# A change to a kernel

A Trainium2 kernel in raw Bass. Each change is traced through the code before it is run; then its result is given, and at the end why.

## The inputs

From the reference program:

~~~python
D_MODEL = 2048
BATCH = 1
SEQ = 256
DEPTH = 1
MEM_LEN = 256
CHUNK = 64
EPS = 1e-6
GLA_HEADS = 4
GLA_DK = D_MODEL // 16
GLA_DV = D_MODEL // 8
GLA_QK = GLA_HEADS * GLA_DK
GLA_V = GLA_HEADS * GLA_DV
GLA_RANK = 16
GLA_TAU = 16.0
GDN_HEADS = 8
GDN_DK = D_MODEL // 16
GDN_DV = D_MODEL // 16
GDN_QK = GDN_HEADS * GDN_DK
GDN_V = GDN_HEADS * GDN_DV
CONV_W = 4
XA_HEADS = 4
XA_DH = D_MODEL // 8
XA_W = XA_HEADS * XA_DH
N_BRANCH = 3
D_FF = ((8 * D_MODEL // 3 + 255) // 256) * 256
IN_SIZES = (GLA_QK, GLA_QK, GLA_V, GLA_RANK, GLA_V,
            2 * GDN_QK + GDN_V, GDN_HEADS, GDN_HEADS, GDN_V,
            XA_W, N_BRANCH * D_MODEL)
W_IN_COLS = sum(IN_SIZES)
kernel_name = "hybrid_gla_gdn_memxattn_macaron"
_drawn_inputs = setup_inputs
def setup_inputs(seed: int = 0) -> dict:
    key = jax.random.key(seed)
    ks = iter(list(jax.random.split(key, 40)))
    L = DEPTH
    def dense(shape, fan_in):
        return jax.random.normal(next(ks), shape, jnp.float32) * (fan_in ** -0.5)
    def gain(n):
        return 1.0 + 0.02 * jax.random.normal(next(ks), (L, n), jnp.float32)
    x = jax.random.normal(next(ks), (BATCH, SEQ, D_MODEL), jnp.float32)
    mem = jax.random.normal(next(ks), (BATCH, MEM_LEN, D_MODEL), jnp.float32)
    dt = jnp.exp(jax.random.uniform(next(ks), (L, GDN_HEADS), jnp.float32,
                                    jnp.log(1e-3), jnp.log(1e-1)))
    gdn_dt_bias = dt + jnp.log(-jnp.expm1(-dt))
    gdn_a_log = jnp.log(jax.random.uniform(next(ks), (L, GDN_HEADS), jnp.float32, 1.0, 16.0))
    return {
        "x": x,
        "mem": mem,
        "n_ffn1_pre": gain(D_MODEL),
        "w_ffn1_gu": dense((L, D_MODEL, 2 * D_FF), D_MODEL),
        "w_ffn1_down": dense((L, D_FF, D_MODEL), D_FF),
        "n_ffn1_post": gain(D_MODEL),
        "n_mix_pre": gain(D_MODEL),
        "w_in": dense((L, D_MODEL, W_IN_COLS), D_MODEL),
        "gla_w_lr2": dense((L, GLA_RANK, GLA_QK), GLA_RANK),
        "gla_b_lr": 0.1 * jax.random.normal(next(ks), (L, GLA_QK), jnp.float32),
        "gla_norm": gain(GLA_DV),
        "gdn_conv": dense((L, CONV_W, 2 * GDN_QK + GDN_V), CONV_W),
        "gdn_a_log": gdn_a_log,
        "gdn_dt_bias": gdn_dt_bias,
        "gdn_norm": gain(GDN_DV),
        "mem_norm": gain(D_MODEL),
        "w_mem_kv": dense((L, D_MODEL, 2 * XA_W), D_MODEL),
        "w_up_gla": dense((L, GLA_V, D_MODEL), GLA_V),
        "w_up_gdn": dense((L, GDN_V, D_MODEL), GDN_V),
        "w_up_xa": dense((L, XA_W, D_MODEL), XA_W),
        "w_out": dense((L, D_MODEL, D_MODEL), D_MODEL),
        "n_mix_post": gain(D_MODEL),
        "n_ffn2_pre": gain(D_MODEL),
        "w_ffn2_gu": dense((L, D_MODEL, 2 * D_FF), D_MODEL),
        "w_ffn2_down": dense((L, D_FF, D_MODEL), D_FF),
        "n_ffn2_post": gain(D_MODEL),
    }
def setup_inputs(seed=0):
    import zlib
    import numpy as np
    out = dict(_drawn_inputs(seed))
    spreads = {}
    factors = {'n_ffn1_pre': 2.868,
     'n_ffn1_post': 4.085,
     'gla_norm': 132.684,
     'gdn_norm': 132.445,
     'mem_norm': 29.717,
     'n_mix_post': 3.944,
     'n_ffn2_pre': 18.825,
     'n_ffn2_post': 93.76,
     'gla_b_lr': 2.807}
    for name, (base, spread) in spreads.items():
        noise = np.random.default_rng([zlib.crc32(name.encode()), seed]).standard_normal(out[name].shape)
        drawn = base * np.exp(spread * noise) if base else spread * noise
        out[name] = __import__('jax').numpy.asarray(drawn.astype(out[name].dtype))
    for name, factor in factors.items():
        out[name] = (out[name] * factor).astype(out[name].dtype)
    return out
~~~

## The kernel

This version passes the check below. Parts that the changes do not touch are left out, as marked.

~~~python
import math
import concourse.bass as bass
from concourse import mybir
from contextlib import ExitStack
D = 2048
SEQ = 256
P = 128
NT = SEQ // P
D_FF = ((8 * D // 3 + 255) // 256) * 256
CW = 512
UK = 2
RING = 4
LOOK = RING
EPS = 1e-6
GLA_H, GLA_DK, GLA_DV = 4, D // 16, D // 8
# ... lines 16 to 18 left out
GLA_QK, GLA_V, RANK = GLA_H * GLA_DK, GLA_H * GLA_DV, 16
# ... lines 20 to 36 left out
KT_D = D // P
KT_F = D_FF // P
KT_O = GLA_V // P
U_D, U_F, U_O = KT_D // UK, KT_F // UK, KT_O // UK
N_GU = D_FF // CW
NG = 4
# ... lines 43 to 47 left out
UB, QB = {}, {}
_u = _q = 0
for _name, _n in PHASES:
    UB[_name], QB[_name] = _u, _q
    _u += _n
# ... lines 53 to 59 stand in the diff
LOADED = 48
NORMS = [(R_X, None), (R_MEM, None), (R_D1, None), (R_H1, None), (R_OUT, 0), (R_OUT, 1), (R_H2, None), (R_D2, 0), (R_D2, 1)]
SKEW = RING
# ... lines 63 to 69 stand in the diff
    f32r = mybir.dt.float32r
# ... lines 71 to 73 left out
    AXX = mybir.AxisListType.X
    ds = bass.ds
    with ExitStack() as ctx:
        def sb(name, shape, dt=fp32):
            return ctx.enter_context(nc.sbuf_tensor(name, shape, dt))
        def overlay(*groups):
            made = {}
            most, size = 0, {fp32: 4, f32r: 4}
            for group in groups:
                total = 0
                with ExitStack() as c:
                    for name, shape, dt in group:
                        made[name] = c.enter_context(nc.sbuf_tensor(name, shape, dt))
                        n = size[dt]
                        for s in shape[1:]:
                            n *= s
                        total += -(-n // 32) * 32
                most = max(most, total)
            sb("held_" + groups[0][0][0], [P, most // 4])
            return made
        sems = {}
        def sem(name):
            if name not in sems:
                sems[name] = ctx.enter_context(nc.semaphore(name))
            return sems[name]
        def once(name):
            for of, names in ONCE.items():
                if name in names:
                    return sem(of), names.index(name) + 1
# ... lines 103 to 105 left out
        ov = overlay(
            [("act_hi", [P, KT_F, SEQ], f32r), ("act_lo", [P, KT_F, SEQ], f32r)],
            [("u_hi", [P, KT_D, SEQ], f32r), ("u_lo", [P, KT_D, SEQ], f32r),
             ("o_hi", [P, 3, KT_O, SEQ], f32r), ("o_lo", [P, 3, KT_O, SEQ], f32r),
             ("msum", [P, NT, CW], fp32), ("mtmp", [P, NT, CW], fp32)],
            [("below", [P, 2 * KT_D, SEQ], fp32), ("mkn", [P, NT, CW], fp32), ("mvn", [P, NT, CW], fp32),
             ("mkT", [P, 4, SEQ], fp32), ("wsm", [P, KT_D, 32], fp32), ("wsmh", [P, KT_D, 32], f32r),
             ("wsml", [P, KT_D, 32], f32r), ("small_T", [32, SEQ], fp32)],
            [("below_post", [P, 80, SEQ], fp32), ("post_a", [P, 2, CW], fp32)],
            [("below_lr", [P, 80, SEQ], fp32), ("lrT", [RANK, SEQ], fp32), ("lr2g", [RANK, P], fp32)],
            [("res_mix", [P, NT, D], fp32), ("post_mix", [P, D], fp32)],
            [("vec", [4 * KT_D + 4, P], fp32), ("convn", [TAPS * 24, P], fp32)])
        act_hi, act_lo, u_hi, u_lo = ov["act_hi"], ov["act_lo"], ov["u_hi"], ov["u_lo"]
        o_hi, o_lo, msum, mtmp = ov["o_hi"], ov["o_lo"], ov["msum"], ov["mtmp"]
        mkn, mvn, mkT, wsm, wsmh, wsml = (ov[k] for k in ("mkn", "mvn", "mkT", "wsm", "wsmh", "wsml"))
        small_T, vec, convn, post_a = ov["small_T"], ov["vec"], ov["convn"], ov["post_a"]
        res_mix, post_mix, lrT, lr2g = ov["res_mix"], ov["post_mix"], ov["lrT"], ov["lr2g"]
        U4 = [P, 4, P]
        ov = overlay(
            [("x_hi", [P, KT_D, SEQ], f32r), ("x_lo", [P, KT_D, SEQ], f32r)],
            [("sq", [P, 8, P], fp32), ("decT", U4, fp32), ("dec", U4, fp32), ("zb", U4, fp32),
# ... lines 127 to 137 left out
        sq, decT, dec, zb, kbn, kend, qe = (ov[k] for k in ("sq", "decT", "dec", "zb", "kbn", "kend", "qe"))
        zg, gqk, cb, xqT, ge, gq = (ov[k] for k in ("zg", "gqk", "cb", "xqT", "ge", "gq"))
        att, rg, mkh, mvh = (ov[k] for k in ("att", "rg", "mkh", "mvh"))
# ... lines 141 to 143 left out
        ov = overlay(
            [("nat", [P, NT, D], fp32), ("res", [P, 2, NT, CW], fp32)],
            [("pr", [P, 4, NT, CW], fp32), ("yr", [P, 10, SEQ], fp32)],
# ... lines 147 to 152 stand in the diff
        attnT = yr[:, 8:10, :].rearrange("p a (b c) -> p (a b) c", c=P)
# ... lines 154 to 156 left out
        state = yr[:, 3, :].rearrange("p (b c) -> p b c", c=P)
# ... lines 158 to 163 stand in the diff
        lsn = xqT[:, 0, :]
        lsl = xqT[:, 1, :]
        prob, probT = gq, ge
        ggo = gqk
        masks = sb("masks", [P, 8, P])
        ident = masks[:, 0, :]
        onesr = sb("onesr", [P, P], f32r)
        ones = onesr[:, :].bitcast(fp32)
# ... lines 172 to 175 left out
        lev = masks[:, 1:8, :]
        blk = sb("blk", [P, 6, P], mybir.dt.bfloat16)
# ... lines 178 to 185 left out
        stw = sb("stw", [P, 4, NT, GDN_H])
        gs = sb("gs", [P, 14, 2])
# ... lines 188 to 193 stand in the diff
        rsw = sb("rsw", [P, 7, NT])
        rs = sb("rs", [P, 7, NT])
        bias_c = sb("bias_c", [P, 1])
        mx = sb("mx", [P, 4, NT])
        oss = sb("oss", [P, 4])
        gss = sb("gss", [P, NT])
        junk = sb("junk", [P, CW], mybir.dt.bfloat16)
        acc = ctx.enter_context(nc.psum_tensor("acc", [P, 2, NT, CW], fp32))
        mix = ctx.enter_context(nc.psum_tensor("mix", [P, 4, CW], fp32))
        def m4(b):
            return mix[:, b, :].rearrange("p (u n) -> p u n", n=P)
        def m2(b):
            return mix[:, b, :].rearrange("p (u n) -> p u n", n=SEQ)
# ... lines 207 to 223 left out
        def at(base, i, per, j):
# ... lines 225 to 240 stand in the diff
        def _(sp):
            def load(n, j, pieces):
# ... lines 243 to 245 left out
                col, left = 0, LOADED
# ... lines 247 to 312 left out
        def _(pl):
# ... lines 314 to 327 left out
            rows = lambda v: v.rearrange("o (k p) -> (o k) p", p=P)
# ... lines 329 to 339 left out
            for l in range(7):
                m = 1 << l
                nb = P // (2 * m)
                for h in range(2):
                    part = lev[:, l, :].rearrange("p (b h m) -> p b h m", h=2, m=m)[:, :, h, :]
                    first = (1 - h) * m
# ... lines 346 to 349 left out
            for l in range(1, 7):
                m = 1 << l
                same = blk[:, l - 1, :].rearrange("p (b m) -> p b m", m=m)
# ... lines 353 to 359 stand in the diff
                             (alog[:, :], a["gdn_a_log"].broadcast_to([P, GDN_H])),
                             (dtb[:, :], a["gdn_dt_bias"].broadcast_to([P, GDN_H]))):
                pl.dma_start(dst, src).then_inc(sem("small_in"), 16)
# ... lines 363 to 373 left out
            def fetch(c):
# ... lines 375 to 379 left out
                pl.dma_start(post_a[:, c % 2], a["n_ffn1_post"][:, c * CW:(c + 1) * CW].broadcast_to([P, CW])).then_inc(sem(f"res_in{c % 2}"), 16)
            def fetch_block(b, post):
                pl.dma_start(block_post[b][:, :], post.broadcast_to([P, D])).then_inc(sem("post_in"), 16)
# ... lines 383 to 385 left out
            pl.engine_nop().then_inc(sem("act_lo"), 1)
# ... lines 387 to 393 stand in the diff
                pl.dma_start(res[:, c % 2], mem_v[:, :, c * CW:(c + 1) * CW]).then_inc(sem(f"mem_in{c % 2}"), 16)
# ... lines 395 to 406 left out
            pl.dma_start(wsm[:, :, 0:RANK], w_all[:, :, IN_LR:IN_LR + RANK]).then_inc(sem("wsm_in"), 16)
            pl.dma_start(wsm[:, :, RANK:32], w_all[:, :, IN_B:IN_B + 2 * GDN_H]).then_inc(sem("wsm_in"), 16)
# ... lines 409 to 412 left out
                pl.dma_start(mv_v[:, :, i * CW:(i + 1) * CW], mvn[:, :, :]).then_inc(sem("mv_stored"), 16)
# ... lines 414 to 420 stand in the diff
                pl.dma_start(lr2g[:, :], a["gla_w_lr2"][0][:, ds(g * P, P)]).then_inc(sem("mkv_in"), 16)
                pl.memset(att[:, 0, :, :], 0.0).then_inc(sem("att_zero"), 1)
                pl.wait_ge(sem("group_consts"), g * 3 + 3)
                for dst, o in ((zbh, 10), (zbl, 12)):
                    ins = pl.tensor_tensor(dst[:, :, :].rearrange("p (h t) n -> p h t n", t=NT),
                                           tri[:, :].unsqueeze(1).unsqueeze(1).broadcast_to([P, 2, NT, P]),
# ... lines 427 to 445 stand in the diff
            rsqrt(R_OUT, t=1)
            for c in range(4):
# ... lines 448 to 454 stand in the diff
            rsqrt(R_D2, True, 1)
        @block.tensor
        def _(pe):
# ... lines 458 to 568 left out
                        pe.wait_ge(sem("act_lo"), (f + 1) * N_GU + 1)
                pe.wait_ge(sem("act_lo"), (f + 1) * N_GU)
# ... lines 571 to 621 left out
            def mixer_steps(slot, g):
# ... lines 623 to 654 left out
                    pe.wait_ge(sem("mkv_in"), g * 48 + 48)
# ... lines 656 to 670 left out
                if j == 6:
# ... lines 672 to 681 left out
                    for mt in range(2):
                        for t in range(NT):
# ... lines 684 to 703 stand in the diff
                                             start=True, stop=True)
# ... lines 705 to 714 stand in the diff
                if j == 9:
                    need("xa_lo", g + 2)
# ... lines 717 to 736 left out
                if j == 20:
                    need("pairs_ready")
                    nc.tensor.transpose(m4(3)[:, 1, :], pairs[:, 0, :], ident).then_inc(sem("pairs_turned"), 1)
                if j == 21:
# ... lines 741 to 747 stand in the diff
# ... lines 748 to 767 left out
                if j == 23:
                    need("vn_ready", g * 2 + 2)
                    for h in range(2):
                        nc.tensor.matmul(m4(2)[:, 2 * h, :], attnT[:, 2 * h, :], vnew[:, 2 * h, :], start=True, stop=True)
# ... lines 772 to 789 stand in the diff
                          QB["proj"] // 2 + g * 2 + c // 2, (lambda j: mixer_steps(j, mixed)) if mixed is not None else small_steps)
            def gate_logits(p, mixed):
# ... lines 792 to 795 left out
            def mixture(n):
                pe.wait_ge(sem("m_ready"), n + 1)
# ... lines 798 to 803 stand in the diff
                        chunk(UB[f"up{p}"] + k * U_O, k * U_O, U_O, o_hi[:, br], o_lo[:, br], k % 2,
                              QB[f"up{p}"] // 2 + k // 2, lambda j: mixture(2 * p) if j == 13 else None)
# ... lines 806 to 844 left out
        def _(ac):
# ... lines 846 to 853 left out
            def slots(n0, i, per, tasks, until=None):
                for j in range(per):
                    if until is None or j + LOOK < until:
                        split(at(n0, i, per, j), (i, n0, per), j)
                    tasks(j)
# ... lines 859 to 901 left out
            def blocks(v):
                return v.rearrange("p k (t q l) -> p (k t) q l", t=NT, l=32)
            def upper_act(n, dst):
                ac.wait_ge(sem("act_swapped"), 256 * n + 256)
# ... lines 906 to 1023 left out
            def mixer_steps(slot, g):
# ... lines 1025 to 1082 left out
                if j == 9:
                    need("gla_in")
                    act(gqk[:, 0, :], m2(3)[:, 0, :], ACT.Copy, scale=GLA_DK ** -0.5)
                    act(gqk[:, 1, :], m2(3)[:, 1, :], ACT.Copy).then_inc(sem("gqk_ready"), 1)
                if j == 10:
                    need("gla_lr")
                    act(lsl, mix[:, 3, 0:SEQ], ACT.Abs, bias=blr[:, 0:1]).then_inc(sem("lsl"), 1)
                    need("lsl", g * 2 + 1)
# ... lines 1091 to 1099 stand in the diff
                        lo = 1 if n == 0 else 0
# ... lines 1101 to 1104 left out
                if j == 19:
                    need("gla_s", g * 4 + 4)
                    act(bias_c[:, :], cb[:, 0, P - 1:P], ACT.Copy, scale=1.0 / GLA_TAU).then_inc(sem("bias_c"), 1)
# ... lines 1108 to 1121 left out
                if j == 23:
                    need("gdn_o")
                    act(osq[:, :, :], m4(2), ACT.Square).then_inc(sem("osq_ready"), 1)
                if j == 24:
# ... lines 1126 to 1129 left out
                    need("oss_ready")
# ... lines 1131 to 1154 stand in the diff
                            ac.wait_ge(sem("h_stored"), 4 * 16)
                            ac.wait_ge(t_lo, half_tiles(T_U + 4))
                        elif mixed is not None:
                            free_chunk(c, mixed)
                        take_out(at(UB["proj"], g, 4 * U_D, (c + 1) * U_D - 1), c % 2, pr[:, c], R_H1)
                slots(UB["proj"], g, 4 * U_D, tasks)
            def gate_logits(p, mixed):
# ... lines 1162 to 1167 stand in the diff
                        k = TAKE_AT.index(j)
                        if mixed is not None:
                            free_chunk(k, mixed)
                        elif k == 0:
                            ac.wait_ge(sem("m_ready"), 2 * p)
                        take_out(UB[f"gates{p}"] + (k + 1) * U_D - 1, k % 2, gates[:, k], R_H1)
                slots(UB[f"gates{p}"], 0, 6 * U_D, tasks)
            def mixture(n):
                upper(T_M + n, x_hi[:, 4 * n:4 * n + 4, :], 0, scale=0.5)
            def up(p):
                def tasks(j):
                    if j % U_O == 0:
                        k = j // U_O
                        if k == 0:
                            ac.wait_ge(acc_out[1], QB[f"gates{p}"] // 2 + 3)
                        act(gates[:, k], gates[:, k], ACT.Tanh, scale=0.5).then_inc(sem("gate_ready"), 1)
                    if j == 13:
                        mixture(2 * p)
                slots(UB[f"up{p}"], 0, 6 * U_O, tasks)
            def output():
                def tasks(j):
                    if j == 1:
                        mixture(3)
                    if j % U_D == U_D - 1 and j < 3 * U_D:
                        c = j // U_D
                        square_product(UB["out"] + j, c % 2, 1, c)
                    if j == 4 * U_D - SKEW - 1:
                        square_rows(None, 1, 0)
                    if j == 4 * U_D - 3:
                        upper_rows(1, 0, 0)
                        square_rows(UB["out"] + 4 * U_D - 1, 1, 1)
                    if j == 4 * U_D - 2:
                        upper_rows(1, 1, 0)
# ... lines 1201 to 1208 left out
            for s in range(RING):
# ... lines 1210 to 1212 left out
                act(whi[:, s], raw[:, s], ACT.Copy).then_inc(hi_ready, 1)
# ... lines 1214 to 1217 left out
                gu(0, i, False)
# ... lines 1219 to 1226 stand in the diff
            up(1)
# ... lines 1228 to 1235 left out
        def _(ve):
            tt, stt, ts = nc.vector.tensor_tensor, nc.vector.scalar_tensor_tensor, nc.vector.tensor_scalar
# ... lines 1238 to 1241 left out
            def slots(n0, i, per, tasks, until=None):
                for j in range(per):
                    tasks(j)
                    if until is None or j + LOOK < until:
                        split(at(n0, i, per, j), j)
# ... lines 1247 to 1263 left out
            def first_lower(f, c):
                rows = slice(4 * c, 4 * c + 4)
                lower((T_X, T_H2)[f] + c, x_lo[:, rows, :], x_hi[:, rows, :], c % 2, (0, 3 * KT_D)[f] + 4 * c)
            def lower_rows(f, c, t):
                v = mix[:, 2 * c:2 * c + 2, :].rearrange("p b (k s) -> p (b k) s", s=SEQ)
                rows, gain = slice(t * P, (t + 1) * P), (0, 3 * KT_D)[f] + 4 * c
# ... lines 1270 to 1342 left out
                ins.then_inc(sem("act_turned"), 1)
# ... lines 1344 to 1347 left out
                   ALU.subtract).then_inc(sem("act_lo"), 1)
# ... lines 1349 to 1362 left out
            def down(f):
                n0, q = UB[f"down{f + 1}"], QB[f"down{f + 1}"] // 2
                def tasks(j):
                    if j == 0 and i == 0:
                        turn(f, (f + 1) * N_GU - 1, q)
                    if j == 9 and i == 0:
                        lower_act((f + 1) * N_GU - 1, act_lo[:, KT_F - 4:KT_F, :], act_hi[:, KT_F - 4:KT_F, :])
                    if f == 0 and i == 0 and j == 3:
                        ve.wait_ge(sem("vecT_ready"), 3)
                    if f == 0 and i == 0 and j in (3, 8, 13, 18):
                        c = (j - 3) // 5
                        rows = slice(4 * c, 4 * c + 4)
                        lower(T_MEM + c, x_lo[:, rows, :], x_hi[:, rows, :], c % 2, 2 * KT_D + 4 * c)
                    if f == 0 and i == 0 and j == 19:
                        norm_sum(R_MEM)
                    if j % U_F == U_F - 1 and (f, i, j) != (1, 1, 2 * U_F - 1):
                        take_product(at(n0, i, 2 * U_F, j), j // U_F, 2 * f, 2 * i + j // U_F)
                for i in range(2):
                    slots(n0, i, 2 * U_F, tasks, 2 * U_F if (f, i) == (1, 1) else None)
            def memory():
                def tasks(j):
                    if j == 0:
                        norm_sum(R_D1)
                    if j in (1, 3, 5, 7):
                        residual(0, R_D1, (j - 1) // 2)
                    if j in (3, 5, 7, 9):
                        c = (j - 3) // 2
                        rows = slice(4 * c, 4 * c + 4)
                        lower(T_U + c, u_lo[:, rows, :], u_hi[:, rows, :], c % 2, KT_D + 4 * c)
                    if j == 11:
                        norm_sum(R_H1)
                    if j == SPLIT_SMALL:
                        ve.wait_ge(*once("wsm_hi"))
                        tt(wsml[:, :, :], wsm[:, :, :], wsmh[:, :, :].bitcast(fp32), ALU.subtract).then_inc(once("wsm_lo")[0], 1)
                slots(UB["mem"], 0, 4 * U_D, tasks)
            def small_steps(j):
# ... lines 1399 to 1403 left out
                if j == 4:
# ... lines 1405 to 1410 left out
                    nc.vector.tensor_copy(ghr[:, :, :], st[:, 0]).then_inc(once("g_hi")[0], 1)
# ... lines 1412 to 1414 left out
                    ve.wait_ge(*once("g_lo"))
                if j == 8:
                    ve.wait_ge(*once("exp_g"))
                    nc.vector.tensor_copy(st[:, 1].rearrange("p t h -> p (t h)"), mix[:, 2, 0:16]).then_inc(once("g_out")[0], 1)
                    ve.wait_ge(*once("g_out"))
                    ve.wait_ge(*once("beta"))
                    tt(stw[:, 0], mix[:, 2, 16:32].rearrange("p (t h) -> p t h", t=NT), st[:, 1], ALU.subtract).then_inc(once("g_rest")[0], 1)
# ... lines 1422 to 1427 stand in the diff
                    return
                need = lambda name, n=None: ve.wait_ge(sem(name), g + 1 if n is None else n)
# ... lines 1430 to 1481 left out
                if j == 6:
# ... lines 1483 to 1488 left out
                    tt(attnT, m4(0), decT[:, :, :], ALU.mult).then_inc(sem("l_ready"), 1)
                    need("qexp_ready")
                    tt(qe[:, :, :], conv[:, 0:2, P:2 * P], qe[:, :, :], ALU.mult).then_inc(sem("qe_ready"), 1)
                for n in range(4):
                    if j == 13 + 2 * n:
                        need("gla_s", g * 4 + n + 1)
                        if n == 0:
# ... lines 1496 to 1523 stand in the diff
                if j == 10:
                    need("lsl", g * 2 + 1)
                    ts(lsn, mix[:, 3, 0:SEQ], blr[:, 0:1], 0.0, ALU.add, ALU.min).then_inc(sem("lsn_ready"), 1)
# ... lines 1527 to 1534 left out
                for n in range(4):
# ... lines 1536 to 1552 left out
                    if j == 12 + 2 * n:
# ... lines 1554 to 1556 left out
                        for li, l in levels:
                            e, q_, k_ = ge[:, li, :], gqk[:, 0, :], gqk[:, 1, :]
                            tt(part(gq[:, li, :], 0, l, 0), part(k_, 0, l, 0), part(e, 0, l, 0), ALU.mult)
                            tt(part(gq[:, li, :], 0, l, 1), part(q_, 1, l, 1), part(e, 1, l, 1), ALU.mult)
# ... lines 1561 to 1566 stand in the diff
                    need("pairs_turned")
                    tt(att1, m4(3)[:, 1, :], tri[:, :], ALU.mult).then_inc(sem("att_upper"), 1)
                    need("att_upper")
                    tt(att[:, 1], att[:, 1], own, ALU.add).then_inc(sem("att_sum"), 1)
                    need("gxe_ready")
                    tt(gq[:, 0, 0:P], gqk[:, 0, P:2 * P], ge[:, 0, 0:P], ALU.mult)
                    tt(gq[:, 0, P:2 * P], gqk[:, 1, 0:P], ge[:, 0, P:2 * P], ALU.mult).then_inc(sem("gx_ready"), 1)
# ... lines 1574 to 1585 left out
                if j == 25:
# ... lines 1587 to 1590 left out
                    ins.then_inc(sem("ggo_ready"), 1)
                    need("orn_ready")
                    need("zg_ready")
                    for h in range(2):
                        for t in range(NT):
# ... lines 1596 to 1612 stand in the diff
            def up(p):
                def tasks(j):
                    if j % U_O == U_O - 1:
                        k = j // U_O
                        n, br = 2 * p + k // 3, k % 3
# ... lines 1618 to 1631 left out
            def output():
                def tasks(j):
                    if j == 1:
                        mixture(3)
                    if j % U_D == U_D - 1 and j < 3 * U_D:
                        take_product(UB["out"] + j, j // U_D % 2, 1, j // U_D)
                    if j == 4 * U_D - SKEW:
                        take_rows(None, 1, 0)
                        norm_sum(R_OUT, 0)
                    if j == 4 * U_D - 3:
                        residual_rows(1, 0, 0)
                        residual_rows(1, 0, 1)
                    if j == 4 * U_D - 2:
                        lower_rows(1, 0, 0)
                        take_rows(UB["out"] + 4 * U_D - 1, 1, 1)
                        norm_sum(R_OUT, 1)
                    if j == 4 * U_D - 1:
                        lower_rows(1, 1, 0)
                        residual_rows(1, 1, 0)
                slots(UB["out"], 0, 4 * U_D, tasks)
            ve.wait_ge(sem("vecT_ready"), 1)
            for s in range(RING):
# ... lines 1654 to 1656 left out
                tt(wlo[:, s], raw[:, s], whi[:, s].bitcast(fp32), ALU.subtract).then_inc(lo_ready, 1)
# ... lines 1658 to 1661 left out
                gu(0, i, False)
# ... lines 1663 to 1670 stand in the diff
            up(1)
# ... lines 1672 to 1711 left out
~~~

## The check

Each version is built for the chip and then run in the instruction-level simulator with its race detector on. The run must end, and the outputs must be finite and agree with the reference within bounds. A version can fail by a data race, a semaphore race, a deadlock, NaN or inf, wrong values, a read of memory that it has not written, or a refusal by the build. The simulator fills memory that was never written with NaN and refuses most reads of bytes that still belong to an earlier tile.

## Change 1, to the kernel above

~~~diff
--- before.py
+++ after.py
@@ -53,7 +53,11 @@
     _q += CHUNKS[_name]
 N_UNITS = _u
 SPLIT_SUMS = 27
-STEP_AT = ([0, 1, None, 2, 3, SPLIT_SUMS, 4, 5, None] + list(range(6, 26)) + [None, 26] + 32 * [None])
+OUT_AT, LAST_OUT_AT = 11, 42
+SUBST = 28
+STEP_AT = ([0, 1, None, 2, 3, SPLIT_SUMS, 4, 5, None] + list(range(6, 14)) + [SUBST] + list(range(14, 26)) + 32 * [None])
+BLOCK = 16
+LEVELS = (4, 5, 6)
 TAKE_AT = [U_D - 1, 2 * U_D - 1, STEP_AT.index(22) + 2, 4 * U_D - 1, 5 * U_D - 1, 6 * U_D - 1]
 T_X, T_MEM, T_U, T_M, T_H2 = 0, 4, 8, 12, 16
 R_X, R_MEM, R_D1, R_H1, R_OUT, R_H2, R_D2 = range(7)
@@ -63,7 +67,7 @@
 SPLIT_SMALL = 20
 ONCE = {"act_once": ("wsm_hi", "small_T_ready", "small_out", "tanh_b", "lrT_ready", "softplus", "exp_g", "exp_rest"),
         "pe_once": ("small_done", "small_rows", "lrT_done", "gsum_done"),
-        "dve_once": ("wsm_lo", "beta", "a_bias", "softplus_sum", "logdecay", "g_hi", "g_lo", "g_out", "g_rest", "neg_beta")}
+        "dve_once": ("wsm_lo", "beta", "a_bias", "softplus_sum", "logdecay", "g_hi", "g_lo", "g_out", "g_rest", "neg_beta", "eye")}
 LOG_SCALE = -0.5 * math.log(GDN_D)
 def hybrid_layer(nc, a, out, h_dram, mk_dram, mv_dram):
     fp32 = mybir.dt.float32
@@ -147,6 +151,8 @@
             [("gates", [P, 6, NT, CW], fp32)])
         nat, res, pr, yr, gates = (ov[k] for k in ("nat", "res", "pr", "yr", "gates"))
         turned, swapped = nat[:, 0, D // 2:D], nat[:, 1, D // 2:D]
+        o_turned, o_swapped = (v[:, :, :].rearrange("p t n -> p (t n)") for v in (msum, mtmp))
+        o_blocks = o_swapped.rearrange("p (q b l) -> p b q l", q=4, l=32)
         conv = yr[:, 0:6, :]
         rn = yr[:, 6:10, :].rearrange("p a b -> p (a b)")
         lmat = yr[:, 6:8, :].rearrange("p a (b c) -> p (a b) c", c=P)
@@ -158,6 +164,10 @@
         xinv, tinv, xleft = sq[:, 0:4, :], sq[:, 4:6, :], sq[:, 6:8, :]
         lleft = [mkh[:, 0, :], mkh[:, 1, :]] + [t[:, 2 * i:2 * i + 2, :].rearrange("p u n -> p (u n)")
                                                 for t in (dec, decT) for i in range(2)]
+        rows_of = sq[:, :, :].rearrange("p a n -> p (a n)")
+        lrow = rows_of.rearrange("p (r u c) -> p r u c", u=4, c=BLOCK)
+        xcol = mkh[:, 0, 0:4 * BLOCK].rearrange("p (u r) -> p u r", r=BLOCK)
+        term = mkh[:, 0, 4 * BLOCK:8 * BLOCK].rearrange("p (u r) -> p u r", r=BLOCK)
         def halves(v, l, h):
             return v.rearrange("p u (b h m) -> p u b h m", h=2, m=1 << l)[:, :, :, h, :]
         osq, og = decT, dec
@@ -188,6 +198,7 @@
         cwg = sb("cwg", [P, TAPS * 3, 2])
         blr = sb("blr", [P, 1])
         cst = sb("cst", [P, 2])
+        eye = sb("eye", [P, BLOCK])
         halfn = sb("halfn", [P, NT])
         ssp = sb("ssp", [P, 7, NT, 4])
         ssum = sb("ssum", [P, 7, NT])
@@ -225,16 +236,17 @@
             return base + i * per + j
         def norm_at(k, t=None):
             return NORMS.index((k, t)) + 1
-        def swap_quarters(n):
-            pl = nc.gpsimd
-            pl.wait_ge(sem("act_turned"), n + 1)
-            pl.wait_ge(sem("act_lo"), n + 1)
+        def swap_quarters(dst, src, done):
             for j in range(4):
                 for q in range(4):
-                    pl.dma_start(swapped[32 * j:32 * j + 32, q * 256:(q + 1) * 256],
-                                 turned[32 * q:32 * q + 32, j * 256:(j + 1) * 256]).then_inc(sem("act_swapped"), 16)
+                    nc.gpsimd.dma_start(dst[32 * j:32 * j + 32, q * 256:(q + 1) * 256],
+                                        src[32 * q:32 * q + 32, j * 256:(j + 1) * 256]).then_inc(done, 16)
+        def swap_act(n):
+            nc.gpsimd.wait_ge(sem("act_turned"), n + 1)
+            nc.gpsimd.wait_ge(sem("act_lo"), n + 1)
+            swap_quarters(swapped, turned, sem("act_swapped"))
         def groups_done(eng, count):
-            for name in ("gdn_lo", "gla_lo", "xa_lo"):
+            for name in ("out_turned", "xa_lo"):
                 eng.wait_ge(sem(name), count + 1)
         block = ctx.enter_context(nc.Block())
         @block.sync
@@ -353,7 +365,7 @@
                 select(same, ALU.is_ge, 0.0, 0, [[-m, P // m], [0, m]], 1)
                 select(same, ALU.is_ge, 0.0, m - 1, [[m, P // m], [0, m]], -1)
             pl.engine_nop().then_inc(sem("all_consts"), 1)
-            for name in ("gdn_lo", "gla_lo", "xa_lo"):
+            for name in ("out_turned", "xa_lo"):
                 pl.engine_nop().then_inc(sem(name), 1)
             for dst, src in ((gnorm[:, :], a["gla_norm"].broadcast_to([P, GLA_DV])),
                              (dnorm[:, :], a["gdn_norm"].broadcast_to([P, GDN_D])),
@@ -387,7 +399,7 @@
             for c in range(4):
                 if c == 2:
                     for n in range(N_GU):
-                        swap_quarters(n)
+                        swap_act(n)
                 if c >= 2:
                     pl.wait_ge(t_done, T_MEM + c - 1)
                     pl.wait_ge(sem("squared"), 8 * R_MEM + 2 * (c - 1))
@@ -414,7 +426,12 @@
             pl.wait_ge(sem("mk_stored"), 2 * 16)
             pl.wait_ge(sem("mv_stored"), 2 * 16)
             pl.wait_ge(unit_used, UB["proj"])
-            with pl.Fori(0, NG) as g:
+            def swap_out(g):
+                pl.wait_ge(sem("out_turned"), g + 2)
+                if g:
+                    pl.wait_ge(sem("out_lo"), g)
+                swap_quarters(o_swapped, o_turned, sem("out_swapped"))
+            for g in range(NG):
                 groups_done(pl, g)
                 pl.dma_start(mkh[:, :, :], mk_v[:, ds(g * 2, 2), :]).then_inc(sem("mkv_in"), 16)
                 pl.dma_start(mvh[:, :, :], mv_v[:, :, ds(g * 256, 256)]).then_inc(sem("mkv_in"), 16)
@@ -427,19 +444,27 @@
                                            gs[:, o:o + NT, :].rearrange("p t h -> p h t").unsqueeze(3).broadcast_to([P, 2, NT, P]),
                                            ALU.mult)
                 ins.then_inc(sem("grhs_ready"), 1)
+                if g:
+                    swap_out(g - 1)
                 pl.wait_ge(sem("silu_zr"), g + 1)
                 zg4 = zg[:, :, :].rearrange("p t (h n) -> p (t h) n", h=2)
                 pl.tensor_tensor(zg4, zg4, dnorm[:, :].unsqueeze(1).broadcast_to([P, 4, P]), ALU.mult).then_inc(sem("zg_ready"), 1)
                 pl.tensor_tensor(rg[:, :, :], rg[:, :, :], gnorm[:, :].unsqueeze(1).broadcast_to([P, NT, 256]),
                                  ALU.mult).then_inc(sem("rg_ready"), 1)
                 pl.wait_ge(sem("l_ready"), g + 1)
-                for l in range(1, 7):
+                pl.wait_ge(sem("mkv_in"), g * 48 + 48)
+                spare = [mk_dram[g * 256 + 4 * o:g * 256 + 4 * o + 4, :].rearrange("a b -> (a b)") for o in range(P // BLOCK)]
+                for o in range(P // BLOCK):
+                    rows = slice(o * BLOCK, (o + 1) * BLOCK)
+                    pl.dma_start(spare[o].rearrange("(r u c) -> r u c", u=4, c=BLOCK), lmat[rows, :, rows]).then_inc(sem("blocks_out"), 16)
+                for i, l in enumerate(LEVELS):
                     dst, src = lleft[l - 1].rearrange("p (u b m) -> p u b m", u=4, m=1 << l), halves(lmat, l, 0)
-                    if l == 1:
-                        one = ones[:, 0:P // 2].rearrange("p (b m) -> p b m", m=1 << l).unsqueeze(1)
-                        pl.tensor_tensor(dst, src, one.broadcast_to([P, 4, P // 4, 2]), ALU.mult).then_inc(sem("lleft_ready"), 1)
-                    else:
-                        pl.tensor_copy(dst, src).then_inc(sem("lleft_ready"), 1)
+                    pl.tensor_copy(dst, src).then_inc(sem("lleft_ready"), 1)
+                pl.wait_ge(sem("blocks_out"), (g + 1) * (P // BLOCK) * 16)
+                for o in range(P // BLOCK):
+                    pl.dma_start(rows_of[o * BLOCK:(o + 1) * BLOCK, :],
+                                 spare[o].unsqueeze(0).broadcast_to([BLOCK, 4 * BLOCK * BLOCK])).then_inc(sem("blocks_in"), 16)
+            swap_out(NG - 1)
             pl.wait_ge(unit_used, UB["up1"])
             fetch_block(1, a["n_mix_post"])
             rsqrt(R_OUT, t=0)
@@ -448,7 +473,7 @@
                 store_h(1, c)
             rsqrt(R_H2)
             for n in range(N_GU, 2 * N_GU):
-                swap_quarters(n)
+                swap_act(n)
             pl.wait_ge(unit_used, UB["down2"])
             fetch_block(2, a["n_ffn2_post"])
             rsqrt(R_D2, True, 0)
@@ -684,20 +709,16 @@
                             ins = nc.tensor.transpose(m2(3)[:, mt, t * P:(t + 1) * P], prob[:, t, mt * P:(mt + 1) * P], ident)
                     ins.then_inc(sem("xa_pT"), 1)
                 if j == 7:
-                    need("l_ready")
-                    for u in range(4):
-                        ins = nc.tensor.transpose(m4(0)[:, u, :], lmat[:, u, :], ident)
-                    ins.then_inc(sem("ux_done"), 1)
                     need("probT_ready")
                     for b in range(2):
                         for mt in range(2):
                             ins = nc.tensor.matmul(m2(3)[:, b, :], mvh[:, mt, b * P:(b + 1) * P], probT[:, mt, :],
                                                    start=mt == 0, stop=mt == 1)
                     ins.then_inc(sem("xa_o"), 1)
-                for l in range(1, 7):
+                for i, l in enumerate(LEVELS):
                     if j == 6 + 2 * l:
-                        need("xt_ready", g * 6 + l)
-                        need("lleft_ready", g * 6 + l)
+                        need("xt_ready", g * 3 + i + 1)
+                        need("lleft_ready", g * 3 + i + 1)
                         for h in range(2):
                             two = slice(2 * h, 2 * h + 2)
                             nc.tensor.matmul(m4(0)[:, h, :], lleft[l - 1][:, h * P:(h + 1) * P], halves(xinv[:, two, :], l, 1),
@@ -705,10 +726,10 @@
                             ins = nc.tensor.transpose(m4(2)[:, h, :], xleft[:, h, :], ident)
                         ins.then_inc(sem("ux_done"), 1)
                     if j == 7 + 2 * l:
-                        if l == 1:
+                        if i == 0:
                             need("kb_ready")
-                        need("z_ready", g * 7 + l + 1)
-                        need("tinv_ready", g * 6 + l)
+                        need("z_ready", g * 3 + i + 1)
+                        need("tinv_ready", g * 3 + i + 1)
                         for h in range(2):
                             ins = nc.tensor.matmul(m4(1)[:, h, :], tinv[:, h, :], zb[:, h, :], start=True, stop=True)
                         ins.then_inc(sem("xz_done"), 1)
@@ -741,7 +762,7 @@
                     need("gx_ready")
                     nc.tensor.matmul(mix[:, 3, 0:P], gq[:, 0, P:2 * P], gq[:, 0, 0:P], start=True, stop=True).then_inc(sem("gla_x"), 1)
                 if j == 20:
-                    need("x_ready", g * 7 + 7)
+                    need("x_ready", g * 4 + 4)
                     for h in range(2):
                         nc.tensor.matmul(m4(0)[:, h, :], xinv[:, 2 * h, :], vb[:, 2 * h, :], start=True, stop=True)
                         ins = nc.tensor.matmul(m4(2)[:, h, :], kbn[:, h, :], xinv[:, 2 * h + 1, :], start=True, stop=True)
@@ -772,18 +793,6 @@
                         nc.tensor.matmul(m4(2)[:, 2 * h + 1, :], attnT[:, 2 * h + 1, :], vnew[:, 2 * h + 1, :], start=True, stop=False)
                         ins = nc.tensor.matmul(m4(2)[:, 2 * h + 1, :], qe[:, h, :], state[:, h, :], start=False, stop=True)
                     ins.then_inc(sem("gdn_o"), 1)
-                if j == 26:
-                    need("ggo_ready")
-                    for b in range(2):
-                        for t in range(NT):
-                            ins = nc.tensor.transpose(m2(3)[:, b, t * P:(t + 1) * P], ggo[:, t, b * P:(b + 1) * P], ident)
-                    ins.then_inc(sem("gla_oT"), 1)
-                if j == 26:
-                    need("og_ready")
-                    for h in range(2):
-                        for t in range(NT):
-                            ins = nc.tensor.transpose(m2(0)[:, h, t * P:(t + 1) * P], og[:, 2 * h + t, :], ident)
-                    ins.then_inc(sem("gdn_oT"), 1)
             def group(g, mixed):
                 for c in range(4):
                     chunk(at(UB["proj"], g, 4 * U_D, c * U_D), c * U_D, U_D, u_hi, u_lo, c % 2,
@@ -798,6 +807,7 @@
                 transposed(T_M + n, msum[:, :, :], 0)
             def up(p):
                 groups_done(pe, NG)
+                pe.wait_ge(sem("out_lo"), NG)
                 for n2 in range(2):
                     for br in range(3):
                         k = 3 * n2 + br
@@ -1091,9 +1101,9 @@
                     act(lsl, lsl, ACT.Exp, scale=-1.0).then_inc(sem("lsl"), 1)
                     need("lsl", g * 2 + 2)
                     act(lsl, lsl, ACT.Ln, bias=1.0).then_inc(sem("lsl_ready"), 1)
-                for l in range(1, 7):
+                for i, l in enumerate(LEVELS):
                     if j == 6 + 2 * l:
-                        need("ux_done", g * 7 + l + 1)
+                        need("ux_done", g * 3 + i + 1)
                         act(tinv, m4(2)[:, 0:2, :], ACT.Copy).then_inc(sem("tinv_ready"), 1)
                 for n in range(4):
                     if j == 11 + 2 * n:
@@ -1131,24 +1141,25 @@
                     act(oss[:, :], oss[:, :], ACT.Ln, scale=1.0 / GDN_D, bias=cst[:, 0:1]).then_inc(sem("oln"), 1)
                     need("oln")
                     act(oss[:, :], oss[:, :], ACT.Exp, scale=-0.5).then_inc(sem("orn_ready"), 1)
-                if j == 26:
-                    need("gla_oT")
-                    act(o_hi[:, 0, ds(g * 2, 2), :], m2(3), ACT.Copy).then_inc(sem("gla_hi"), 1)
-                if j == 26:
-                    need("gdn_oT")
-                    act(o_hi[:, 1, ds(g * 2, 2), :], m2(0), ACT.Copy).then_inc(sem("gdn_hi"), 1)
+            def outputs(g):
+                ac.wait_ge(sem("out_swapped"), 256 * g + 256)
+                for br in range(2):
+                    ins = act(blocks(o_hi[:, br, ds(g * 2, 2), :]), o_blocks[:, 4 * br:4 * br + 4], ACT.Copy)
+                ins.then_inc(sem("out_hi"), 1)
             def free_chunk(c, mixed):
                 if c < 4:
                     for name in (("gdn_in",), ("gdn_in", "silu_zr"), ("gla_in", "gla_o"), ("xa_in", "silu_zr"))[c]:
                         ac.wait_ge(sem(name), mixed + 1)
                 else:
                     groups_done(ac, mixed + 1)
-            def group(g, mixed):
+            def group(g, mixed, last=None):
                 def tasks(j):
                     if mixed is None:
                         small_steps(j)
                     else:
                         mixer_steps(j, mixed)
+                    if last is not None and j == OUT_AT:
+                        outputs(last)
                     if j in TAKE_AT:
                         c = TAKE_AT.index(j)
                         if mixed is None and c == 0:
@@ -1162,6 +1173,8 @@
                 def tasks(j):
                     if mixed is not None:
                         mixer_steps(j, mixed)
+                        if j in (OUT_AT, LAST_OUT_AT):
+                            outputs(mixed - (j == OUT_AT))
                     elif j == 1:
                         mixture(2 * p - 1)
                     if j in TAKE_AT:
@@ -1219,8 +1232,9 @@
             down(0)
             memory()
             group(0, None)
-            with ac.Fori(1, NG) as g:
-                group(g, g - 1)
+            group(1, 0)
+            with ac.Fori(2, NG) as g:
+                group(g, g - 1, g - 2)
             gate_logits(0, NG - 1)
             up(0)
             gate_logits(1, None)
@@ -1422,6 +1436,8 @@
                     stt(st[:, 3], st[:, 2], -1.0, stw[:, 3], ALU.mult, ALU.mult).then_inc(once("neg_beta")[0], 1)
                     ve.wait_ge(*once("neg_beta"))
                     ve.wait_ge(*once("exp_rest"))
+                    nc.vector.tensor_reduce(eye[:, :], ident.rearrange("p (o c) -> p c o", c=BLOCK), AXX, ALU.add).then_inc(once("eye")[0], 1)
+                    ve.wait_ge(*once("eye"))
             def mixer_steps(slot, g):
                 j = STEP_AT[slot]
                 if j is None:
@@ -1496,28 +1512,31 @@
                             need("att_zero")
                         else:
                             need("att_ready", g * 4 + n)
-                def left(l):
-                    need("x_ready", g * 7 + l)
+                def left(i):
+                    need("x_ready", g * 4 + i + 1)
+                    l = LEVELS[i]
                     nc.vector.tensor_copy(xleft.rearrange("p h (t b m) -> p (h t) b m", t=NT, m=1 << l),
                                           halves(xinv, l, 0)).then_inc(sem("xt_ready"), 1)
-                for l in range(7):
-                    if l == 0 and j == 7:
-                        need("ux_done", g * 7 + 1)
-                        tt(zb[:, :, :], m4(0), lev[:, 0, :].unsqueeze(1).broadcast_to([P, 4, P]), ALU.mult).then_inc(sem("z_ready"), 1)
-                        need("z_ready", g * 7 + 1)
-                        tt(xinv, ident.unsqueeze(1).broadcast_to([P, 4, P]), zb[:, :, :], ALU.subtract).then_inc(sem("x_ready"), 1)
-                        left(1)
-                    if l and j == 6 + 2 * l:
-                        need("ux_done", g * 7 + l + 1)
+                def substitute(first, last):
+                    for r in range(first, last):
+                        n = g * 31 + 2 * r
+                        need("substituted", n + 1)
+                        tt(term[:, :, r + 1:], lrow[:, r + 1:, :, r].rearrange("p r u -> p u r"),
+                           xcol[:, :, r:r + 1].broadcast_to([P, 4, BLOCK - 1 - r]), ALU.mult).then_inc(sem("substituted"), 1)
+                        need("substituted", n + 2)
+                        tt(xcol[:, :, r + 1:], xcol[:, :, r + 1:], term[:, :, r + 1:], ALU.subtract).then_inc(sem("substituted"), 1)
+                for i, l in enumerate(LEVELS):
+                    if j == 6 + 2 * l:
+                        need("ux_done", g * 3 + i + 1)
                         tt(zb[:, 0:2, :], m4(0)[:, 0:2, :], blk[:, l - 1, :].unsqueeze(1).broadcast_to([P, 2, P]),
                            ALU.mult).then_inc(sem("z_ready"), 1)
-                    if l and j == 7 + 2 * l:
-                        need("xz_done", g * 6 + l)
+                    if j == 7 + 2 * l:
+                        need("xz_done", g * 3 + i + 1)
                         upper = halves(xinv, l, 1)
                         tt(upper, upper, m4(1)[:, 0:2, :].rearrange("p h (t b m) -> p (h t) b m", t=NT, m=1 << l),
                            ALU.subtract).then_inc(sem("x_ready"), 1)
-                        if l < 6:
-                            left(l + 1)
+                        if i < 2:
+                            left(i + 1)
                 if j == 8:
                     need("xa_hi")
                     tt(o_lo[:, 2, ds(g * 2, 2), :], m2(3), o_hi[:, 2, ds(g * 2, 2), :].bitcast(fp32), ALU.subtract).then_inc(sem("xa_lo"), 1)
@@ -1561,6 +1580,20 @@
                             tt(part(gq[:, li, :], 1, l, 0), part(k_, 1, l, 0), part(e, 1, l, 0), ALU.mult)
                             ins = tt(part(gq[:, li, :], 1, l, 1), part(q_, 0, l, 1), part(e, 0, l, 1), ALU.mult)
                         ins.then_inc(sem("gqe_ready"), 1)
+                if j == 12:
+                    need("blocks_in", (g + 1) * (P // BLOCK) * 16)
+                    nc.vector.tensor_copy(xcol, eye[:, :].unsqueeze(1).broadcast_to([P, 4, BLOCK])).then_inc(sem("substituted"), 1)
+                    substitute(0, 5)
+                if j == 13:
+                    substitute(5, 10)
+                if j == SUBST:
+                    substitute(10, BLOCK - 1)
+                    need("substituted", g * 31 + 31)
+                    tt(xinv.rearrange("p u (o r) -> p u o r", r=BLOCK),
+                       xcol.unsqueeze(2).broadcast_to([P, 4, P // BLOCK, BLOCK]),
+                       blk[:, LEVELS[0] - 1, :].rearrange("p (o r) -> p o r", r=BLOCK).unsqueeze(1).broadcast_to([P, 4, P // BLOCK, BLOCK]),
+                       ALU.mult).then_inc(sem("x_ready"), 1)
+                    left(0)
                 if j == 20:
                     need("pairs_ready")
                     tt(att0, pairs[:, 0, :], tri[:, :], ALU.mult)
@@ -1596,17 +1629,39 @@
                             u = 2 * h + t
                             ins = stt(og[:, u, :], m4(2)[:, u, :], oss[:, u:u + 1], zg[:, t, h * P:(h + 1) * P], ALU.mult, ALU.mult)
                     ins.then_inc(sem("og_ready"), 1)
-                if j == 26:
-                    need("gla_hi")
-                    tt(o_lo[:, 0, ds(g * 2, 2), :], m2(3), o_hi[:, 0, ds(g * 2, 2), :].bitcast(fp32), ALU.subtract).then_inc(sem("gla_lo"), 1)
-                if j == 26:
-                    need("gdn_hi")
-                    tt(o_lo[:, 1, ds(g * 2, 2), :], m2(0), o_hi[:, 1, ds(g * 2, 2), :].bitcast(fp32), ALU.subtract).then_inc(sem("gdn_lo"), 1)
-            def group(g, mixed):
-                slots(UB["proj"], g, 4 * U_D, small_steps if mixed is None else (lambda j: mixer_steps(j, mixed)))
+                if j == 25:
+                    need("ggo_ready")
+                    v = o_turned.rearrange("p (j w b l) -> p w b j l", j=4, w=2, l=32)
+                    for t in range(NT):
+                        nc.vector.transpose(v[:, 0].rearrange("p (k t) j l -> p t k j l", t=NT)[:, t],
+                                            ggo[:, t, :].rearrange("p (k j l) -> p k j l", j=4, l=32))
+                    need("og_ready")
+                    nc.vector.transpose(v[:, 1], og[:, :, :].rearrange("p b (j l) -> p b j l", l=32)).then_inc(sem("out_turned"), 1)
+            def outputs(g):
+                ve.wait_ge(sem("out_hi"), g + 1)
+                view = lambda v, br: v[:, br, ds(g * 2, 2), :].rearrange("p k (t q l) -> p (k t) q l", t=NT, l=32)
+                for br in range(2):
+                    ins = tt(view(o_lo, br), o_blocks[:, 4 * br:4 * br + 4], view(o_hi, br).bitcast(fp32), ALU.subtract)
+                ins.then_inc(sem("out_lo"), 1)
+            def group(g, mixed, last=None):
+                def tasks(j):
+                    if mixed is None:
+                        small_steps(j)
+                    else:
+                        mixer_steps(j, mixed)
+                    if last is not None and j == OUT_AT + 1:
+                        outputs(last)
+                slots(UB["proj"], g, 4 * U_D, tasks)
             def gate_logits(p, mixed):
-                slots(UB[f"gates{p}"], 0, 6 * U_D, (lambda j: mixer_steps(j, mixed)) if mixed is not None else
-                      (lambda j: mixture(2 * p - 1) if j == 1 else None))
+                def tasks(j):
+                    if mixed is None:
+                        if j == 1:
+                            mixture(2 * p - 1)
+                        return
+                    mixer_steps(j, mixed)
+                    if j in (OUT_AT + 1, LAST_OUT_AT + 1):
+                        outputs(mixed - (j == OUT_AT + 1))
+                slots(UB[f"gates{p}"], 0, 6 * U_D, tasks)
             def mixture(n):
                 rows = slice(4 * n, 4 * n + 4)
                 lower(T_M + n, x_lo[:, rows, :], x_hi[:, rows, :], 0, scale=0.5)
@@ -1663,8 +1718,9 @@
             down(0)
             memory()
             group(0, None)
-            with ve.Fori(1, NG) as g:
-                group(g, g - 1)
+            group(1, 0)
+            for g in range(2, NG):
+                group(g, g - 1, g - 2)
             gate_logits(0, NG - 1)
             up(0)
             gate_logits(1, None)
~~~

### Trace

1. Hunks in order.
- Constants: `STEP_AT` puts step 28 after 13 and drops step 26; `LEVELS = (4, 5, 6)`; `OUT_AT`, `LAST_OUT_AT` are new slots.
- `ONCE` gains "eye".
- Views: `o_turned` on `msum`, `o_swapped`/`o_blocks` on `mtmp`, `lrow` on `sq`, `xcol` and `term` on `mkh`; new tensor `eye`.
- Pool helpers: `swap_quarters` takes its operands; `groups_done` waits `out_turned`, `xa_lo`; starting nops match.
- Pool loop: unrolled, with `swap_out(g - 1)`, 8 DMAs of diagonal blocks to `mk_dram`, three `lleft` copies, 8 broadcast DMAs into `sq`.
- PE: levels 1 to 3 and the step 26 transposes go; counters become `g * 3` and `g * 4`; `up` waits `out_lo`.
- ACT and DVE: `outputs` writes `o_hi`, `o_lo` from `o_blocks`; DVE gains `substitute` and transposes into `o_turned`; group loops are split.

2. Slots. `STEP_AT` has 9 + 8 + 1 + 12 + 32 = 62 entries, and the longest phase has 48. Step 22 is at index 26, so the third `TAKE_AT` is 28, distinct from 31. Step 25 is at slot 29, within the 32 slots of a group.

3. `substituted` counts. One copy plus 15 pairs makes 31 per group. At r = 0 the wait is g*31+1, at r = 7 g*31+15, at r = 14 g*31+29 and then +30, and the final wait `g * 31 + 31` follows the last subtract. Each same-engine read waits on its producer. `xinv` overlaps `lrow`, but that last wait follows the final `lrow` read.

4. `x_ready` is 1 from step 28 and 3 from the levels, matching `g * 4 + 4`. `ux_done` and `xz_done` increment 3 times, matching `g * 3 + i + 1`. These close.

5. Do the block DMAs use live data? `spare[o]` is rows g*256 + 4o to +4 of `mk_dram`; 4 rows of 256 hold 1024 = 16*4*16 elements. Pool waits `mkv_in` at g*48+48 before storing there, so the group's own key load has landed. It waits `blocks_out` at 128(g+1) before reading back, and DVE waits `blocks_in` at 128(g+1). Closed by those waits.

6. `xcol` and `term` take `mkh[:, 0, 0:128]`, formerly the `lleft[0]` area; levels 4 to 6 use `lleft[3]` to `lleft[5]`, which live in `dec` and `decT`. The next group's load of `mkh` follows `groups_done`, hence the `out_turned` issued after substitution. That reuse is ordered.

7. Is `o_swapped` reused too early? `swap_out(g)` waits `out_lo` at g, and DVE raises it after waiting `out_hi`, so both readers of g-1 are finished. For `o_turned`, the group 1 turn at slot 29 follows `outputs(0)` at slot 12, whose chain needs `out_swapped` at 256. Both reuses hold.

8. Which other tensors lie in `msum`? Overlay bytes in the group with `u_hi`: 16384 + 16384 for `u_hi`, `u_lo`; `o_hi` is 3*8*256*4 = 24576, `o_lo` the same. The sum is 81920, so `msum` is bytes 81920 to 86016 and `mtmp` 86016 to 90112. In `("below_lr", [P, 80, SEQ], fp32)` the prefix is 80*256*4 = 81920. So `lrT` is 81920 to 82944 and `lr2g` 82944 to 83456, on partitions 0 to 15. They are columns 0 to 255 and 256 to 383 of `o_turned`. The changed file leaves this overlay alone.

9. Before the change, `msum` was the output mixture buffer and the printed `mixture` work comes after the groups, when `lrT` and `lr2g` are dead. Now DVE writes it in step 25 of every group. Are `lrT` and `lr2g` still live then? `lr2g` is reloaded per group by `pl.dma_start(lr2g[:, :], a["gla_w_lr2"][0][:, ds(g * P, P)])`. `"lrT_ready"` and `"lrT_done"` are in `ONCE`, so `lrT` is produced once for all four groups. The matmul itself is left out, but the per-group `need("gla_lr")` and the per-group weight slice fit a reading of `lrT` in each group. Group 0's turn would therefore replace `lrT` before group 1 uses it.

10. Follow Pool at g = 1. `groups_done(pl, 1)` waits `out_turned` at 2, meaning group 0's turn has already written columns 0 to 1023. Pool then issues the `lr2g` DMA, which writes columns 256 to 383 of partitions 0 to 15. Next come `att` memset, `group_consts`, the two `grhs` operations, and `swap_out(0)`. The `out_turned` wait there is already met. With j = 1, q = 0 `swap_quarters` reads `src[0:32, 256:512]`, which includes exactly the bytes of `lr2g`.

11. Does anything order that DMA's write before the read? Its increment goes to `mkv_in`, and Pool's printed `mkv_in` wait comes only after `l_ready`, later than `swap_out(g - 1)`. The visible wait in between is `group_consts` at g*3+3, whose producers are left out; its name and use for `gs` give no link to `lr2g`. Both DMAs come from Pool, but the Trainium skill's DMA page says that two DMAs through the same engine are not ordered and only the completion semaphore orders them. The write and the read therefore race, at g = 1, 2 and 3. Even if the write happens to land first, group 0's turned outputs in those columns are replaced by weights, on top of the `lrT` loss.

12. Remaining places. `eye` reduces `ident` over 8 blocks and waits on its own increment before use. `up` on PE waits `out_lo` at NG, so the last `o_lo` is covered; `LAST_OUT_AT` 42 plus 1 is below 48. ACT's `Fori(2, NG)` and DVE's Python loop give the same call order. The DVE transposes use 32 by 32 blocks in SBUF, a supported form.

13. Weighing. The overlap of `o_turned` with `lrT` and `lr2g` is the fault. It spoils values, but the unordered `lr2g` write against the `swap_out` read comes up during the run with the detector on, before outputs are compared. A data race is the likely first report.

Verdict before the run: it fails with a data race (chance of passing: 5 in 100).

### Result

The version failed with a data race.

~~~text
RaceCondition: Single-core race (core 0)
READ(msum) without proper synchronization with prior op WRITE(lr2g) that updates mkv_in to 96, but this READ only waited on mkv_in >= 48. Both are SDMA packets (numbered per (queue, engine) ring, over the whole run, in the order their producers registered them): prior is packets on SWDGE queue 0 (qPoolDynamic) engines 0,1,2,3,4,5,6,7,8,9,10,11,12,13,14,15 (#228 on engine 0); current is packets on SWDGE queue 0 (qPoolDynamic) engines 0,1,2,3,4,5,6,7,8,9,10,11,12,13,14,15 (#233 on engine 0): the two DMAs spray these bytes over their engines differently (or the simulator does not know which engin [cut]
Prior Instruction I-2809 :  PL DMACopy out=[dt.float32@lr2g_set:[[128, 16], [1, 128]]] in=[dt.float32@gla_w_lr2_set+128:[[512, 16], [1, 128]]] queue=qPoolDynamic mode=Copy oob_is_err=True cce_op=AluOpType.bypass single_packet=False ant_dge_precooked=False  update:S[mkv_in]+=16
Current Instruction I-2819 :  PL DMACopy out=[dt.float32@mtmp_set+32768:[[1024, 32], [1, 256]]] in=[dt.float32@msum_set+256:[[1024, 32], [1, 256]]] queue=qPoolDynamic mode=Copy oob_is_err=True cce_op=AluOpType.bypass single_packet=False ant_dge_precooked=False  update:S[out_swapped]+=16
~~~

## Trying a fix

Steps 8 to 11 found it: the `lr2g` load raises `mkv_in` to 96, the wait covers 48, and `swap_out(0)` reads `msum_set+256`, the same bytes. `mkn` to `small_T` end below `msum`. `lrT` shares the overlap, so both need bytes of their own.

~~~diff
--- before.py
+++ after.py
@@ -117,5 +117,4 @@
              ("wsml", [P, KT_D, 32], f32r), ("small_T", [32, SEQ], fp32)],
             [("below_post", [P, 80, SEQ], fp32), ("post_a", [P, 2, CW], fp32)],
-            [("below_lr", [P, 80, SEQ], fp32), ("lrT", [RANK, SEQ], fp32), ("lr2g", [RANK, P], fp32)],
             [("res_mix", [P, NT, D], fp32), ("post_mix", [P, D], fp32)],
             [("vec", [4 * KT_D + 4, P], fp32), ("convn", [TAPS * 24, P], fp32)])
@@ -124,5 +123,6 @@
         mkn, mvn, mkT, wsm, wsmh, wsml = (ov[k] for k in ("mkn", "mvn", "mkT", "wsm", "wsmh", "wsml"))
         small_T, vec, convn, post_a = ov["small_T"], ov["vec"], ov["convn"], ov["post_a"]
-        res_mix, post_mix, lrT, lr2g = ov["res_mix"], ov["post_mix"], ov["lrT"], ov["lr2g"]
+        res_mix, post_mix = ov["res_mix"], ov["post_mix"]
+        lrT, lr2g = sb("lrT", [RANK, SEQ]), sb("lr2g", [RANK, P])
         U4 = [P, 4, P]
         ov = overlay(
~~~

With tensors of their own, neither the turned outputs nor the swap touches `lrT` or `lr2g`, and no count changes. The cost is 1024 + 512 = 1536 bytes per partition, because the overlay keeps its 90112 bytes. Left-out tensors are not counted, so the build may refuse. A second race in the new block DMAs may also have been hidden. Both weigh less than the cure. Chance of passing: 77 in 100.

The patched version was refused by the build.

~~~text
AssertionError: ran out of SBUF while allocating tensor junk (dt.bfloat16[128, 512]); need 1024B, have 760B (base=228584, top=229344)
  line 1765, in kernel: hybrid_layer(nc, aps, out, h, mk, mv)
  line 211, in hybrid_layer: junk = sb("junk", [P, CW], mybir.dt.bfloat16)
  line 82, in sb: return ctx.enter_context(nc.sbuf_tensor(name, shape, dt))
~~~

### A second try, on top of the first

The first try was never simulated: its cause stands untested, its patch fell short of space. The build stops at `junk`, which needs 1024 bytes and has 760, so 264 are missing. The first patch had added 1024 for `lrT` and 512 for `lr2g`. Giving `lr2g` bytes that are already held returns 512. The change leaves such bytes: `blk` has six masks of 256 bytes, and the printed readers now take only indices 3 to 5, since `LEVELS` is 4 to 6. `lr2g` fits masks 0 and 1 exactly; that no left-out line reads those is likely, not shown. Allocating `lr2g` and releasing it just before `blk` gives both one start, as `overlay` does. Pool writes the masks before `all_consts`, so Pool waits for that before the first load.

~~~diff
--- before.py
+++ after.py
@@ -124,5 +124,5 @@
         small_T, vec, convn, post_a = ov["small_T"], ov["vec"], ov["convn"], ov["post_a"]
         res_mix, post_mix = ov["res_mix"], ov["post_mix"]
-        lrT, lr2g = sb("lrT", [RANK, SEQ]), sb("lr2g", [RANK, P])
+        lrT = sb("lrT", [RANK, SEQ])
         U4 = [P, 4, P]
         ov = overlay(
@@ -185,4 +185,6 @@
         highB = sb("highB", [P, P])
         lev = masks[:, 1:8, :]
+        with ExitStack() as c:
+            lr2g = c.enter_context(nc.sbuf_tensor("lr2g", [RANK, P], fp32))
         blk = sb("blk", [P, 6, P], mybir.dt.bfloat16)
         vecT = sb("vecT", [P, 4 * KT_D + 4])
@@ -427,4 +429,5 @@
             pl.wait_ge(sem("mv_stored"), 2 * 16)
             pl.wait_ge(unit_used, UB["proj"])
+            pl.wait_ge(sem("all_consts"), 1)
             def swap_out(g):
                 pl.wait_ge(sem("out_turned"), g + 2)
~~~

The 264 missing bytes become 248 spare, so `junk` fits. `lr2g` ends at byte 512 of `blk`, below index 3 at byte 768, and later loads still follow `groups_done`. The new wait asks for a count that Pool has already posted, so it cannot block. What remains is a left-out reader of masks 0 or 1, and a fault in the substitution or its block DMAs that no run has yet reached. Chance of passing: 74 in 100.

The patched version passed the check.

The run confirms that the patched version builds and passes; it was not run on a chip. The separation cures the fault and keeps every part of the change. It gives up masks 0 and 1 of `blk`, which `lr2g` overwrites. That no left-out line reads them was a guess, which the pass supports. The `all_consts` wait was not tested alone, so its need is not proven. Cutting `blk` to its three used masks, with its fill and indices, is another place.

## Why change 1 failed

The rule that decides the case is from the Trainium skill's DMA page: sharing a queue does not order a DMA that reads bytes after an earlier DMA that writes them; a wait on the first one's full completion count does.

Before the change the load stood on `msum` too, but the printed lines turned outputs through PSUM then and used `msum` only for the later mixture.

A chip could be harmed too: if the load lands before the copy reads, group 0's turned outputs in those bytes are replaced by weights. Waiting for the load before the copy would not save them, because the load would then always land first (not run).

The trace in hindsight. Steps 8 and 10 hold and decided the case: the byte sums placed the load inside the copied columns, and the walk through Pool named the very pair reported. The doubt left in step 11, whether a left-out `group_consts` producer orders the pair, is settled by the race report.

Step 9's claim that `lrT` is read in every group rests on left-out lines and was not reported. It is likely a second fault, since group 0's turn writes those bytes. The patched version does not have that overlap, because `lrT` has a tensor of its own.

To carry over. When a change gives an overlaid buffer an earlier use, add up the byte offsets of every other group in that overlay and check which of its tensors are still loaded or read during the new use. Where a DMA reads or writes bytes that an earlier DMA writes, even on the same queue, look for a wait on the earlier one's full semaphore count. Before moving a tensor out of an overlay, count the space left, or look for held bytes that the change has freed.
